# A change to a kernel

A Trainium2 kernel in raw Bass. Each change is traced through the code before it is run; then its result is given, and at the end why.

## The inputs

From the reference program:

~~~python
D_MODEL = 1024
BATCH = 1
SEQ = 512
DEPTH = 1
DEC_BATCH = 8
DEC_SEQ = 16
PAST_LEN = 512
CHUNK = 64
D_CONV = 1024
CONV_W = 3
N_RET_HEADS = 4
RET_DK = 256
RET_DV = 512
D_RET_QK = N_RET_HEADS * RET_DK
D_RET_V = N_RET_HEADS * RET_DV
D_FF = 2816
ROPE_BASE = 10000.0
LN_EPS = 1e-5
GN_EPS = 1e-6
ALPHA = (2 * DEPTH) ** 0.25
BETA = (8 * DEPTH) ** -0.25
SPLITS = (D_CONV, D_CONV, D_CONV, D_RET_QK, D_RET_QK, D_RET_V, D_RET_V, D_MODEL, D_MODEL)
D_IN = sum(SPLITS)
kernel_name = "hybrid_shortconv_retention_macaron_deepnorm_step"
_drawn_inputs = setup_inputs
def setup_inputs(seed: int = 0) -> dict:
    key = jax.random.key(seed)
    ks = jax.random.split(key, 24)
    f32 = jnp.float32
    def nrm(k, shape, scale):
        return jax.random.normal(k, shape, f32) * scale
    def gain(k):
        return 1.0 + nrm(k, (DEPTH, D_MODEL), 0.02)
    def bias(k):
        return nrm(k, (DEPTH, D_MODEL), 0.02)
    col_scale = jnp.concatenate([
        jnp.full((n,), BETA if i in (2, 5) else 1.0, f32) for i, n in enumerate(SPLITS)])
    return {
        "x_prompt": nrm(ks[0], (BATCH, SEQ, D_MODEL), 1.0),
        "x_sample": nrm(ks[1], (DEC_BATCH, DEC_SEQ, D_MODEL), 1.0),
        "cache_conv": nrm(ks[2], (DEPTH, DEC_BATCH, CONV_W - 1, D_CONV), 1.0),
        "state_ret": nrm(ks[3], (DEPTH, DEC_BATCH, N_RET_HEADS, RET_DK, RET_DV), 1.0),
        "ln1_g": gain(ks[4]),
        "ln1_b": bias(ks[5]),
        "ffn1_w_up": nrm(ks[6], (DEPTH, D_MODEL, 2 * D_FF), D_MODEL ** -0.5),
        "ffn1_w_down": nrm(ks[7], (DEPTH, D_FF, D_MODEL), BETA * D_FF ** -0.5),
        "w_in": nrm(ks[8], (DEPTH, D_MODEL, D_IN), D_MODEL ** -0.5) * col_scale,
        "conv_w": nrm(ks[9], (DEPTH, CONV_W, D_CONV), CONV_W ** -0.5),
        "w_conv_br": nrm(ks[10], (DEPTH, D_CONV, D_MODEL), BETA * D_CONV ** -0.5),
        "w_ret_br": nrm(ks[11], (DEPTH, D_RET_V, D_MODEL), BETA * D_RET_V ** -0.5),
        "w_out": nrm(ks[12], (DEPTH, D_MODEL, D_MODEL), BETA * D_MODEL ** -0.5),
        "ln2_g": gain(ks[13]),
        "ln2_b": bias(ks[14]),
        "ffn2_w_up": nrm(ks[15], (DEPTH, D_MODEL, 2 * D_FF), D_MODEL ** -0.5),
        "ffn2_w_down": nrm(ks[16], (DEPTH, D_FF, D_MODEL), BETA * D_FF ** -0.5),
        "ln3_g": gain(ks[17]),
        "ln3_b": bias(ks[18]),
    }
def setup_inputs(seed=0):
    import zlib
    import numpy as np
    out = dict(_drawn_inputs(seed))
    spreads = {}
    factors = {'ln2_g': 2.717, 'ln2_b': 2.836, 'ln3_g': 2.875, 'ln3_b': 2.903}
    for name, (base, spread) in spreads.items():
        noise = np.random.default_rng([zlib.crc32(name.encode()), seed]).standard_normal(out[name].shape)
        drawn = base * np.exp(spread * noise) if base else spread * noise
        out[name] = __import__('jax').numpy.asarray(drawn.astype(out[name].dtype))
    for name, factor in factors.items():
        out[name] = (out[name] * factor).astype(out[name].dtype)
    return out
~~~

## The kernel

This version passes the check below. Parts that the changes do not touch are left out, as marked.

~~~python
from contextlib import ExitStack
import concourse.bass as bass
import numpy as np
from concourse import mybir
D = 1024
NP, NS_, TS = 512, 8, 16
NT = NP + NS_ * TS
TT = NT // 128
PT = NP // 128
HALF = NT // 2
KT = D // 128
D_FF = 2816
# ... lines 13 to 15 left out
H, DK, DV = 4, 256, 512
PAST_LEN = 512
ALPHA = 2.0 ** 0.25
LN_EPS, GN_EPS = 1e-5, 1e-6
ROPE_BASE = 10000.0
EARLY = 3
FIRST_UNITS = 3
FIRST_HI = 4
# ... lines 24 to 26 left out
LEAD = 1
X_PIECES = [(half, range(k, k + 2)) for half in range(2) for k in range(0, KT, 2)]
NSPL = 3
# ... lines 30 to 43 stand in the diff
PROJ = QUAD_START[1]
PROJ_BANKS = 2 * 4 + 3 * QUADS + 2 * TT * len(GROUPS) + 2 * TT + 2 * 4
HEADS_BANKS = PROJ_BANKS + 3 * len(PROJECTIONS) + 1 + 2 * 2 + 2 * KT
def stage_of(n):
    return sum(n >= at for at in QUAD_START[1:])
def local(n):
    return n - QUAD_START[stage_of(n)]
def ffn_index(n):
    return n if n < QUADS else n - len(PROJECTIONS)
def banks_of(n):
# ... lines 54 to 61 stand in the diff
    return 4 + sum(is_gate(p) for p in range(q + 1))
GATES = gates_made(len(PROJECTIONS) - 1) + 2
HT_S, HT_M, HT_Q, HT_K, HT_G, HT_W = 0, 512, 640, 768, 773, 776
class Count:
    def __init__(self, at=0):
        self.at = at
    def __call__(self, more=0):
# ... lines 69 to 71 left out
    def add(self, k=1):
        self.at += k
A11, S12, A12, S3, A22, S4 = range(6)
SLOT = {A11: 0, S12: 1, A12: 3, S3: 4, A22: 5, S4: 6}
def operand_order(stage):
    order = [(0, what) for what in range(6)]
    quads, group = QUAD_COUNT[stage], QUAD_GROUP[stage]
# ... lines 79 to 91 left out
def chain_order(stage):
    order = []
    quads, group = QUAD_COUNT[stage], QUAD_GROUP[stage]
# ... lines 95 to 122 left out
def build_layer(nc, a):
# ... lines 124 to 126 left out
    with ctx:
        def sb(name, shape, dt=f32):
            return ctx.enter_context(nc.sbuf_tensor(name, shape, dt))
        def sem(name):
            return ctx.enter_context(nc.semaphore(name))
# ... lines 132 to 142 left out
        mv = sb("mv", [128, TT + 1, 2])
        stats = sb("stats", [128, TT + 1, 12])
        rt = sb("rt", [128, 4, TT + 1])
        convw = sb("convw", [128, 3, KT])
        ones = sb("ones", [128, HALF], f32r)
        odd_even = sb("odd_even", [128, 2])
# ... lines 149 to 154 stand in the diff
            def __init__(self, at=slab):
                self.at = at
            def take(self, name, shape, dt=f32):
                at = self.at
                self.at += -(-4 * int(np.prod(shape[1:])) // 32) * 32
                assert self.at <= end, (name, self.at, end)
                return nc.alloc_sbuf_tensor_at(name, shape, dt, offset=at)
            def level_with(self, other_at):
                self.at += (other_at - self.at) % LEVEL
# ... lines 164 to 187 left out
        def result_tile(q):
            return ccbuf if PROJECTIONS[q][0] == "cc" else ctp[q % 2]
        hm = Region()
        cos, sin = hm.take("cos", [128, NT]), hm.take("sin", [128, NT])
        ht = hm.take("ht", [128, HT_W])
        state = hm.take("state", [128, 4, 2 * DV])
        og_at = hm.at
# ... lines 195 to 198 left out
        qx = hm.take("qx", [128, 2, 144])
        gate_r = Region(xh_at).take("gate_r", [128, KT, NT])
        mix = Region(xl_at).take("mix", [128, KT, NT])
# ... lines 202 to 209 stand in the diff
        SC0 = [0, 512, 896, 1152, 1280]
        rot_at = hm.at
        ogt = Region(hm.at).take("ogt", [128, 1280])
        sc = hm.take("sc", [128, 1424])
        rot = Region(rot_at).take("rot", [128, 2, NT])
        on = Region(hm.at).take("on", [128, 5, DV])
        qkr = Region(hm.at)
        q_raw, k_raw = qkr.take("q_raw", [128, 2, NT]), qkr.take("k_raw", [128, 2, NT])
# ... lines 218 to 229 stand in the diff
        cm = Region(sums_at)
        zh, zl = cm.take("zh", [128, KT, NT], f32r), cm.take("zl", [128, KT, NT], f32r)
        ps = ctx.enter_context(nc.psum_tensor("ps", [128, 8, 512], f32))
# ... lines 233 to 248 left out
        psum_full, psum_free = sem("psum_full"), sem("psum_free")
# ... lines 250 to 260 left out
        dve_step = sem("dve_step")
# ... lines 262 to 266 left out
        x_kept, x_low = sem("x_kept"), sem("x_low")
        z_ready = sem("z_ready")
        root_asked = sem("root_asked")
# ... lines 270 to 275 stand in the diff
        z_saved, y_out, conv_out, sp_out = sem("z_saved"), sem("y_out"), sem("conv_out"), sem("sp_out")
        mean_made, y_done = sem("mean_made"), sem("y_done")
        ones_made = sem("ones_made")
        block = ctx.enter_context(nc.Block())
        def cols(k, w, of):
            return of[:, k * w:(k + 1) * w]
# ... lines 282 to 291 left out
        def tiles_of(v):
            return v[:, :, :].rearrange("p (m h) c -> p m (h c)", h=2)
# ... lines 294 to 297 left out
        def pair(b):
            return ps[:, b:b + 2, 0:HALF]
        def two(v):
            return v.rearrange("p (a b) -> p a b", a=2)
        def one(v):
            return v.rearrange("p o k -> p (o k)")
        def gated_parts(n):
            dp, pt = (n // 2, n % 2) if n < 4 else (n - 4, None)
            dvs = slice(2 * dp, 2 * dp + 2)
            if n < 4:
                def part(t):
                    return t[:, dvs, 256 * pt:256 * pt + 256].rearrange("p k (t r) -> p t k r", t=2)
                tmp = ogt[:, 512 * pt:512 * pt + 512].rearrange("p (t k r) -> p t k r", t=2, k=2)
                return part(ogh), part(ogl), tmp, part(sg)
# ... lines 312 to 319 stand in the diff
        def _(sync):
            ck, qk = Count(), Count()
            def load(n):
                for _ in range(n):
                    c = ck.at
                    if c >= NSPL:
                        sync.wait_ge(chunk_used, c - NSPL + 1)
                    if c in SPLIT:
                        sync.dma_start(raw[:, c % NSPL, halves[0]], a["weights"][c][:, halves[0]]
                                       ).then_inc(raw_half[SPLIT.index(c)], 16)
                        sync.dma_start(raw[:, c % NSPL, halves[1]], a["weights"][c][:, halves[1]]
                                       ).then_inc(raw_loaded[c % NSPL], 16)
                    else:
                        sync.dma_start(raw[:, c % NSPL, :], a["weights"][c]).then_inc(raw_loaded[c % NSPL], 16)
                    ck.add()
            def load_quad(stage):
# ... lines 336 to 338 left out
                for part, what in ((0, S3), (1, A22)):
# ... lines 340 to 342 left out
                    sync.dma_start(qraw[:, slot, :], a["quads"][2 * n + part]).then_inc(quad_loaded[slot], 16)
# ... lines 344 to 348 left out
            def ffn(k):
# ... lines 350 to 357 left out
                if k == 1:
                    sync.wait_ge(merged_ready, KT)
                    for slot in range(4):
                        sync.wait_ge(state_out[slot], 32 * H)
# ... lines 362 to 371 left out
            def spill(q):
                if not is_spilled(q):
                    return
                what, j = PROJECTIONS[q]
                if is_gate(q):
# ... lines 377 to 382 stand in the diff
                sync.dma_start(dst, tiles_of(ctp[q % 2])).then_inc(spilled[q % 2], 16)
            def projections():
                load(3)
# ... lines 386 to 392 left out
                sync.dma_start(a["gate_c"][:, 0:2, :], yr[:, 0:2, :]).then_inc(gates_saved, 16)
                sync.dma_start(a["gate_r"][:, 0:2, :], yr[:, 2:4, :]).then_inc(gates_saved, 16)
# ... lines 395 to 400 left out
                for p in range(2):
                    sync.wait_ge(spilled[p], 16 * spills(len(PROJECTIONS), p))
                for m in range(0, KT, 2):
                    sync.dma_start(yr[:, m:m + 2, :], a["gate_c"][:, m:m + 2, :]).then_inc(gate_c_in[m // 2], 16)
                load(1)
                sync.wait_ge(gate_made, GATES)
                sync.dma_start(a["gate_r"][:, 6:8, :], tiles_of(ccbuf)).then_inc(last_gates_saved, 16)
# ... lines 408 to 414 stand in the diff
            for n in range(KT // 2):
                ms = slice(2 * n, 2 * n + 2)
                sync.dma_start(gate_r[:, ms, :], a["gate_r"][:, ms, :]).then_inc(gate_r_in[n], 16)
# ... lines 418 to 422 left out
            for half in range(2):
                sync.wait_ge(y_done, TT + half)
                sync.dma_start(cols(half, 512, y_rows(TT - 1)), cols(half, 512, y[:, TT - 1, :])).then_inc(y_out, 16)
            assert (ck.at, qk.at) == (CHUNKS, sum(QUAD_COUNT))
        @block.gpsimd
        def _(pool):
            ck, hk, qk = Count(FIRST_HI), Count(FIRST_HI), Count()
# ... lines 430 to 442 left out
            def low():
# ... lines 444 to 446 left out
                part = slice(0, D)
                if c in SPLIT:
                    n, part = SPLIT.index(c), halves[1]
# ... lines 450 to 520 left out
        def _(pe):
# ... lines 522 to 529 left out
            def mm3(out, lhs, rhs, start, stop, adds=False):
                mm(out, lhs[1], rhs[0], start, False, adds)
                mm(out, lhs[0], rhs[1], False, False, adds)
                return mm(out, lhs[0], rhs[0], False, stop, adds)
# ... lines 534 to 550 left out
            def unit(w_of, x_hi, x_lo, kts, x_wait=None):
                b = bank(2)
                for half in range(2):
                    c = slice(half * HALF, (half + 1) * HALF)
# ... lines 555 to 561 stand in the diff
                          before_k=None):
                for half in range(2):
                    before_half(half)
                    c = slice(half * HALF, (half + 1) * HALF)
                    for u, w_of in enumerate(w_ofs):
                        if before_unit:
                            before_unit(half, u)
                        for k in range(kts):
                            if before_k:
                                before_k(half, u, k)
                            last = mm3(ps[:, (own + 2 * u) % 8 + half, 0:HALF], w_of(k),
                                       (x[0][:, k, c], x[1][:, k, c]), k == 0, k == kts - 1)
                        if half == 1:
                            last.then_inc(psum_full, 2)
                            owed[0] = chunk_each
            def unit_of_halves():
# ... lines 578 to 584 left out
                unit(lambda k: (cols(k, 128, wh[:, s, :]), cols(k, 128, wl[:, s, :])), xh, xl, KT, half_wait)
                owed[0] = True
            def unit_of_chunk(x_hi=xh, x_lo=xl, x_wait=None):
                s = chunk()
                unit(lambda k: (cols(k, 128, wh[:, s, :]), cols(k, 128, wl[:, s, :])), x_hi, x_lo, KT, x_wait)
                owed[0] = True
            def natural(n_chunks, l_hi, l_lo, before=None, ends_stage=False, led=None):
                b0 = bk.at - LEAD if led is not None else bk.at
                def product(s, k, t):
# ... lines 594 to 596 left out
                    last = mm3(ps[:, (b0 + t) % 8, :], (l_hi[:, k, tok], l_lo[:, k, tok]),
# ... lines 598 to 809 left out
            def transposed(srcs, done=True):
                b = bank()
                for k, src in enumerate(srcs):
                    last = nc.tensor.transpose(cols(k, 128, ps[:, b, :]), src, ident[:, :])
                    if owed[0]:
                        owed[0] = False
                        last.then_inc(chunk_used, 1)
                last.then_inc(psum_full, 1)
            def head_wait():
                hd.add()
                pe.wait_ge(head_ready, hd())
            def state_products(group, slots):
                for bb in slots:
                    kc.add()
                    pe.wait_ge(keys_masked, kc())
                    for d in range(2):
                        b = bank()
                        last = mm(ps[:, b, :], km[:, bb, d * 128:(d + 1) * 128],
                                  vp[:, (4 * group + bb) // 2, :], True, True)
                    last.then_inc(psum_full, 2)
            def cross(group, i):
                b = bank()
                for bb in range(4):
                    pe.wait_ge(state_in[bb], i * 48 + 16 * (group + 1))
                for d in range(2):
                    for bb in range(4):
# ... lines 836 to 841 stand in the diff
                last.then_inc(psum_full, 1)
            def head(i):
                u0 = bk.at
                natural(4, xh, xl)
                head_wait()
                for t in range(TT):
                    transposed([rot[:, k, t * 128:(t + 1) * 128] for k in range(2)])
                for j in range(TT):
# ... lines 850 to 853 left out
                    for d in range(2):
                        last = mm3(ps[:, b, at:at + n], (kh[:, d, kt], kl[:, d, kt]),
# ... lines 856 to 866 stand in the diff
                        c = SC0[j] + (t - j) * 128
# ... lines 868 to 886 stand in the diff
                    for j in range(PT):
# ... lines 888 to 893 stand in the diff
                    w_ofs = [lambda k, u=u: (cols(2 * k + u, 128, wh[:, s, :]), cols(2 * k + u, 128, wl[:, s, :]))
                             for u in range(2)]
                    if m == 0:
                        bank(4)
                        by_halves(bk.at - 4, w_ofs, (ogh, ogl), 4, lambda half: head_wait())
# ... lines 899 to 905 left out
            def projections():
# ... lines 907 to 913 left out
                unit_of_chunk(zh, zl, lambda half, k: pe.wait_ge(conv_ready, k + 1))
# ... lines 915 to 929 left out
        def _(act):
            bk, root, ad, sn, hi, kept = (Count() for _ in range(6))
            roles, merged = {}, {}
            def result(ins):
                ad.add()
                ins.then_inc(act_done, 1)
            def copy(out, in_, **kw):
                return nc.scalar.activation(out, in_, ACT.Copy, **kw)
            def full(n=1):
                b = bk.at % 8
                bk.add(n)
                act.wait_ge(psum_full, bk())
                return b
# ... lines 943 to 964 left out
            def x_hi_parts(stage):
                for j, t in enumerate((0, 2, 1, 3)):
                    act.wait_ge(t_summed, 4 * stage + j + 1)
                    copy(th[:, t, :], t32[:, t, :]).then_inc(t_hi, 1)
            def window(ffn):
# ... lines 970 to 984 left out
                if ffn == 0:
                    act.dma_start(z[:, 0:PT, :], a["x_prompt"].rearrange("(t p) d -> p t d", p=128)).then_inc(z_in, 16)
                    act.dma_start(z[:, PT, :], a["x_sample"]).then_inc(z_in, 16)
# ... lines 988 to 994 left out
            def gate(n):
                if stage_of(n) == 1:
                    if is_gate(local(n)):
# ... lines 998 to 1003 stand in the diff
                if m % 2 == 0:
                    act.wait_ge(psum_free, merged[n])
                    act.wait_ge(h_ready, 2 * (m // QUADS + 1) + 2 * (m // 2))
                    nc.scalar.activation(quad_tile(1), c, ACT.Sigmoid).then_inc(sig_made, 1)
                else:
                    at = 2 * (m // 2 % 2)
                    act.wait_ge(h_summed, m // 2 + 1)
                    copy(by_tile(hh[:, at:at + 2, :]), c).then_inc(h_hi, 1)
# ... lines 1012 to 1049 left out
            def roots(c0, c1):
                root.add()
                act.wait_ge(root_asked, root())
                result(nc.scalar.activation(rt[:, 1, c0:c1], rt[:, 0, c0:c1], ACT.Sqrt))
# ... lines 1054 to 1102 left out
                    act.dma_start(raw_tile[:, :, :], a["qk"][i, n]).then_inc(qk_in, 16)
# ... lines 1104 to 1106 left out
            def projections():
# ... lines 1108 to 1119 left out
                for k in range(KT):
                    act.wait_ge(conv_made, k // 2 + 1)
                    copy(zh[:, k, :], yr[:, k, :]).then_inc(conv_hi, 1)
                for m in range(2):
                    unit_gate(tiles_of(ccbuf)[:, m, :])
                for m in range(0, KT, 2):
                    bk.add(4)
                    act.wait_ge(psum_free, bk())
                    act.dma_start(a["mix"][:, m:m + 2, :], yr[:, m:m + 2, :]).then_inc(mix_saved, 16)
                    if m == 0:
# ... lines 1130 to 1133 left out
                        for p in range(2):
                            act.wait_ge(spilled[p], 16 * spills(len(PROJECTIONS), p))
                        qk_load(0)
                        state_load(0, 0)
                        act.dma_start(a["conv_state"], cout[:, :, :, :]).then_inc(conv_out, 16)
            def merge_hi(ms):
# ... lines 1140 to 1150 stand in the diff
                    copy(km[:, bb, :], kp[:, st // 2, :].bitcast(f32),
                         scale=odd_even[:, st % 2:st % 2 + 1]).then_inc(keys_masked, 1)
            def state_store(i, group, slots, use):
                for n, slot in enumerate(slots):
                    act.wait_ge(psum_free, bk(use + 2 * n + 2 - bk.at))
                    act.dma_start(dram_state("ret_sample", group, slot, i),
                                  state[:, slot, :].rearrange("p (k e) -> p k e", k=2)
                                  ).then_inc(state_out[slot], 16)
            def head(i):
                u0 = bk.at
# ... lines 1161 to 1166 left out
                bk.add(U_V)
                for t in range(TT):
                    b = full()
# ... lines 1170 to 1215 stand in the diff
                    act.wait_ge(state_out[slot], i * 32 + 16)
                state_load(i, 0)
                if i == H - 1:
# ... lines 1219 to 1230 left out
            act.wait_ge(sp_out, 16 * H)
# ... lines 1232 to 1255 left out
        def _(dve):
            bk, ad, st, hr, zr, root, lo = (Count() for _ in range(7))
            V = nc.vector
            def step(ins):
                st.add()
                ins.then_inc(dve_step, 1)
            def after():
                dve.wait_ge(dve_step, st())
            def full(n=1):
                b = bk.at % 8
                bk.add(n)
                dve.wait_ge(psum_full, bk())
                return b
            def act_result(n=1):
                ad.add(n)
                dve.wait_ge(act_done, ad())
            def tt(out, x, y, op):
                return V.tensor_tensor(out, x, y, op)
            def split(hi, lo, x):
                step(V.tensor_copy(hi, x))
                after()
                return tt(lo, x, hi.bitcast(f32), ALU.subtract)
# ... lines 1278 to 1345 left out
            def conv_sample(j):
                def seqs(v, m):
                    return tile(v, m)[:, NP:NT].rearrange("p (s r) -> p s r", s=NS_)
                parts = [(seqs(ccbuf, m), seqs(cy, m), cache[:, 2 * j + m, :, :], 2 * j + m) for m in range(2)]
# ... lines 1350 to 1368 left out
            def after_projection(q):
                what, j = PROJECTIONS[q]
                c = result_tile(q)
                dve.wait_ge(psum_free, bk())
                if what == "ch":
# ... lines 1374 to 1379 stand in the diff
                    after()
                    dve.wait_ge(gates_saved, 32)
                    tt(yr[:, 2 * j:2 * j + 2, :], tiles_of(c), tiles_of(cy),
                       ALU.mult).then_inc(conv_made, 1)
            def quad(n):
# ... lines 1385 to 1387 left out
                _, y, w = bank_roles(bk.at % 8)
# ... lines 1389 to 1408 left out
                tt(c[:, 3, :], pu[:, n % 2, 2, :], ps[:, w, 0:HALF], ALU.subtract).then_inc(c22_made, 1)
# ... lines 1410 to 1492 left out
            def down(scale, half, tiles=range(TT), residual=z):
                for t in tiles:
                    b = full()
                    zt = cols(half, 512, z[:, t, :])
# ... lines 1497 to 1509 stand in the diff
                step(tt(t, inv, inv, ALU.mult))
                after()
                step(tt(t, t, rt[:, 0, c0:c1], ALU.mult))
                after()
                step(V.tensor_scalar(t, t, -0.5, 1.5, ALU.mult, ALU.add))
                after()
                step(tt(inv, inv, t, ALU.mult))
                after()
# ... lines 1518 to 1658 left out
            def normalise(b, c, out):
                V.tensor_scalar(out, ps[:, b, :], mv[:, c, 0:1], rt[:, 2, c:c + 1],
                                ALU.subtract, ALU.mult).then_inc(psum_free, 1)
            def signal_head():
                after()
                V.memset(rt[:, 3, 5:6], 0.0).then_inc(head_ready, 1)
            def gated(n):
                b = full()
                _, _, tmp, silu = gated_parts(n)
                if n < 4:
                    tt(tmp, ps[:, b, :].rearrange("p (t k r) -> p t k r", t=2, k=2), silu,
                       ALU.mult).then_inc(psum_free, 1)
                else:
                    tt(tmp.rearrange("p k (s r) -> p k s r", s=NS_),
                       ps[:, b, :].rearrange("p (k s r) -> p k s r", k=2, s=NS_)[:, :, :, 0:TS],
                       silu.rearrange("p k (s r) -> p k s r", s=NS_), ALU.mult).then_inc(psum_free, 1)
            def gated_lo(n):
                act_result()
                hi, lo, tmp, _ = gated_parts(n)
                step(tt(lo, tmp, hi.bitcast(f32), ALU.subtract))
            def head(i):
                u0 = bk.at
# ... lines 1681 to 1687 left out
                split(kh[:, :, :], kl[:, :, :], rot[:, :, :]).then_inc(head_ready, 1)
                for t in range(TT):
                    b = full()
# ... lines 1691 to 1719 stand in the diff
                    step(V.bn_stats(stats[:, c, 0:6], ps[:, banks[c], :]))
                after()
                V.memset(rt[:, 3, 0:1], 0.0)
                for c in range(5):
                    step(V.bn_aggr(mv[:, c, :], stats[:, c, 0:6]))
                after()
# ... lines 1726 to 1740 stand in the diff
                        for d in range(2):
                            b = full()
                            s = cols(d, DV, state[:, slot, :])
# ... lines 1744 to 1775 stand in the diff
                        ins = tt(two(yr[:, m, :]), pair(b), two(yr[:, m, :]), ALU.add)
                    else:
# ... lines 1778 to 1780 left out
                def merge(m):
# ... lines 1782 to 1787 left out
                    tt(yr[:, m, :], yr[:, m, :], mix[:, m, :], ALU.add).then_inc(merged_sum, 1)
                def merge_lo(m):
                    dve.wait_ge(merged_hi, m + 1)
                    tt(xl[:, m, :], yr[:, m, :], xh[:, m, :].bitcast(f32), ALU.subtract).then_inc(merged_ready, 1)
# ... lines 1792 to 1828 left out
def decay_tables():
# ... lines 1830 to 1833 left out
    scale = f(DK ** -0.5)
# ... lines 1835 to 1846 left out
def rope_tables():
    f = np.float32
    half = DK // 2
    inv = (f(ROPE_BASE) ** (-np.arange(half, dtype=f) / f(half))).astype(f)
# ... lines 1851 to 1853 left out
IN_AT = dict(zip(("cb", "cc", "ch", "q", "k", "v", "g", "gc", "gr"),
                 (int(c) for c in np.cumsum([0, D, D, D, H * DK, H * DK, H * DV, H * DV, D]))))
# ... lines 1856 to 1866 stand in the diff
    out = []
    def tiled(w, cols):
        return w.reshape(-1, 128, cols).transpose(1, 0, 2).reshape(128, -1)
    def t_unit(w, c):
        out.append(tiled(w[:, c:c + 128], 128))
# ... lines 1872 to 1889 left out
    for first, units in (("gc", (0, 1)), ("gr", (0, 1, 6, 7))):
        for u in units:
            t_unit(w_in, IN_AT[first] + u * 128)
    for j in range(KT):
# ... lines 1894 to 1901 stand in the diff
        natural(w_out, half * 512, 0, KT)
    ffn(ffn2_up, ffn2_down)
    return np.stack(out)
def kernel(x_prompt, x_sample, cache_conv, state_ret, ln1_g, ln1_b, ffn1_w_up, ffn1_w_down, w_in, conv_w,
# ... lines 1906 to 1935 left out
    nc = bacc.Bacc("TRN2", target_bir_lowering=False, num_devices=1)
    ins = {f"in_{k}": v for k, v in ins.items()}
# ... lines 1938 to 1944 stand in the diff
    r = run_bass_kernel_spmd(nc, [ins], core_ids=[0]).results[0]
    r = {k: r[f"out_{k}"] for k in outs}
# ... lines 1947 to 1949 left out
~~~

## The check

Each version is built for the chip and then run in the instruction-level simulator with its race detector on. The run must end, and the outputs must be finite and agree with the reference within bounds. A version can fail by a data race, a semaphore race, a deadlock, NaN or inf, wrong values, a read of memory that it has not written, or a refusal by the build. The simulator fills memory that was never written with NaN and refuses most reads of bytes that still belong to an earlier tile. The race detector takes semaphore waits and drains, with what follows from them, as order. Queue order serves between TensorE's matmuls and transposes, except in the row-tile case below; on another engine it does not order a compute instruction's write after an earlier compute instruction's read, whatever the distance. It also counts as data races, when nothing orders them, two engines on one PSUM bank and 32-partition quadrant, reads included; two matmuls from different row tiles of one tiling mode into one bank and quadrant; and two Pool instructions in which different Q7 cores both read or both write the same 16 partitions, the cores being counted from each operand's start partition. A wait on an engine's compute instruction covers its earlier compute instructions. Most reads of SBUF or PSUM bytes last written under another tensor's name are refused, padding included.

## Change 1, to the kernel above

~~~diff
--- before.py
+++ after.py
@@ -30,14 +30,16 @@
 FFN_CHUNKS = 4 + FT
 QUADS = 2 * PAIRS
 NQRAW = 2
-HEAD_CHUNKS = 12
+HEAD_CHUNKS = 9
+SWISH_TILES = 3
 GATE_UNITS = 6
 SPLIT_AT = 3
 CHUNKS = 2 * FFN_CHUNKS + GATE_UNITS + KT + H * HEAD_CHUNKS + KT
-HEAD_BANKS = 68
+HEAD_BANKS = 62
 SPLIT = (FFN_CHUNKS + SPLIT_AT, CHUNKS - FFN_CHUNKS + SPLIT_AT)
-PROJECTIONS = [(what, j) for j, gates in enumerate((("gc1", "gr1"), ("gc2", "gr2"), ("gc3",), ()))
-               for what in ("cc", "ch", "q", "k") + gates + ("cb",)]
+PROJECTIONS = [(what, j) for j, more in enumerate((("gc1", "gr1", "s0"), ("gc2", "gr2", "s1"), ("gc3", "s2", "s3"),
+                                                 ("s4", "s5")))
+               for what in ("cc", "ch", "q", "k") + more + ("cb",)]
 QUAD_COUNT = (QUADS, len(PROJECTIONS), QUADS)
 QUAD_START = (0, QUADS, QUADS + len(PROJECTIONS))
 QUAD_GROUP = (4, len(PROJECTIONS), 4)
@@ -54,8 +56,14 @@
     return 4 if n == QUAD_START[2] - 1 else 3
 def is_gate(q):
     return PROJECTIONS[q][0][0] == "g"
+def is_swish(q):
+    return PROJECTIONS[q][0][0] == "s"
+def swishes(q):
+    return sum(is_swish(p) for p in range(q))
+def swish_tiles(n):
+    return [(n, 0), (n, 1)] if n < H else [(2 * (n - H) + m, 2) for m in range(2)]
 def is_spilled(q):
-    return PROJECTIONS[q][0] in ("q", "k") or is_gate(q)
+    return PROJECTIONS[q][0] in ("q", "k") or is_gate(q) or is_swish(q)
 def spills(q, parity):
     return sum(is_spilled(p) for p in range(parity, q, 2))
 def gates_made(q):
@@ -149,6 +157,7 @@
         cache = sb("cache", [128, KT, NS_, 2])
         cout = sb("cout", [128, KT, NS_ + 1, 2])
         yr = z[:, :, :].rearrange("p a b -> p (a b)").rearrange("p (a b) -> p a b", a=KT)
+        swish_sig = yr[:, 6:8, :]
         slab = (nc.sbuf_base + 31) // 32 * 32
         end = nc.sbuf_base + nc.sbuf_bytes_remaining
         class Region:
@@ -202,8 +211,8 @@
         vh_at = hm.at
         vh, vl = hm.take("vh", [128, PT, DV], f32r), hm.take("vl", [128, PT, DV], f32r)
         vs = hm.take("vs", [128, DV])
-        on5 = Region(hm.at).take("on5", [128, DV])
-        kd = hm.take("kd", [128, 2, DK])
+        kd, on5 = Region(hm.at).take("kd", [128, TT, DK]), hm.take("on5", [128, DV])
+        sp = hm.take("sp", [128, 2, DV])
         knh, knl = hm.take("knh", [128, PT, DK], f32r), hm.take("knl", [128, PT, DK], f32r)
         vp, kp = hm.take("vp", [128, 4, DV], f32r), hm.take("kp", [128, 4, DK], f32r)
         km = hm.take("km", [128, 4, DK], f32r)
@@ -218,12 +227,11 @@
         hm.level_with(vh_at)
         sch, scl = hm.take("sch", [128, 1280], f32r), hm.take("scl", [128, 1280], f32r)
         rope = Region(hm.at).take("rope", [128, 2, NT])
-        sk = Region(hm.at)
+        sk = Region(og_at)
         k4 = [sk.take(n, [128, DK], f32r) for n in ("k4h", "k4l")]
         sv = Region(hm.at + 2 * 4 * NT)
         v4 = [sv.take(n, [128, DV], f32r) for n in ("v4h", "v4l")]
         sg = hm.take("sg", [128, 4, NT])
-        sp = hm.take("sp", [128, 2, DV])
         z_kept = Region(sums_at).take("z_kept", [128, TT, D])
         y = Region(sums_at).take("y", [128, TT, D])
         squares = t32[:, :, 0:D]
@@ -270,6 +278,8 @@
         head_ready = sem("head_ready")
         packed = sem("packed")
         keys_masked = sem("keys_masked")
+        swish_sig_made, swish_made, swish_in, k4_made = (
+            sem(n) for n in ("swish_sig_made", "swish_made", "swish_in", "k4_made"))
         conv_ready = sem("conv_ready")
         state_in = [sem(f"state_in{i}") for i in range(4)]
         state_out = [sem(f"state_out{i}") for i in range(4)]
@@ -312,8 +322,8 @@
             at = 1024 if n == 4 else 0
             return (ogh[:, dvs, NP:NT], ogl[:, dvs, NP:NT],
                     ogt[:, at:at + 256].rearrange("p (k r) -> p k r", k=2), sg[:, dvs, NP:NT])
-        U_V, U_SC, U_G, U_O0, U_OP, U_G2 = 0, 10, 14, 18, 19, 23
-        U_O1, U_S1A, U_G3, U_T, U_SP, U_OUT, U_S1B, U_S0 = 25, 26, 30, 32, 38, 40, 44, 60
+        U_V, U_K, U_SC, U_O0, U_OP, U_G, U_T = 0, 5, 10, 14, 15, 19, 21
+        U_O1, U_SP, U_T5, U_S1A, U_OUT, U_S1B, U_S0 = 25, 26, 28, 30, 34, 38, 54
         assert U_S0 == U_S1B + 4 + 2 * KT - 4
         assert U_S0 + 8 == HEAD_BANKS
         @block.sync
@@ -377,6 +387,11 @@
                     sync.wait_ge(gate_made, gates_made(q))
                     at = 2 * int(what[2])
                     dst = a["gate_c" if what[1] == "c" else "gate_r"][:, at:at + 2, :]
+                elif is_swish(q):
+                    sync.wait_ge(swish_made, swishes(q + 1))
+                    (h0, m0), (h1, m1) = swish_tiles(int(what[1]))
+                    dst = (a["swish"][h0, :, m0:m1 + 1, :] if h0 == h1 else
+                           a["swish"][h0:h1 + 1, :, m0, :].rearrange("h p c -> p h c"))
                 else:
                     sync.wait_ge(psum_free, PROJ_BANKS + 3 * (q + 1))
                     dst = a["qk"][j, "qk".index(what)]
@@ -408,7 +423,7 @@
                 load(KT - 3)
             ffn(0)
             projections()
-            load((H - 1) * HEAD_CHUNKS + 8 + 2)
+            load((H - 1) * HEAD_CHUNKS + 5 + 2)
             sync.wait_ge(last_gates_saved, 16)
             sync.wait_ge(mix_saved, 16 * 4)
             sync.wait_ge(psum_full, HEADS_BANKS + (H - 1) * HEAD_BANKS + U_T)
@@ -555,7 +570,7 @@
                     for k in range(kts):
                         if x_wait:
                             x_wait(half, k)
-                        last = mm3(ps[:, b + half, 0:HALF], w_of(k), (x_hi[:, k, c], x_lo[:, k, c]),
+                        last = mm3(ps[:, (b + half) % 8, 0:HALF], w_of(k), (x_hi[:, k, c], x_lo[:, k, c]),
                                    k == 0, k == kts - 1)
                     last.then_inc(psum_full, 1)
             def by_halves(own, w_ofs, x, kts, before_half, chunk_each=False, before_unit=None,
@@ -836,6 +851,8 @@
                         s = 16 * (4 * group + bb)
                         mm(ps[32 * bb:32 * bb + 32, b, :], qx[:, d, s:s + 32], cols(d, DV, state[:, bb, :]),
                            d == 0, False)
+                if group == 0:
+                    pe.wait_ge(psum_free, bk(U_O0 - (U_O0 + 1)))
                 for bb in range(4):
                     s = SC0[4] + 16 * (4 * group + bb)
                     last = mm(ps[32 * bb:32 * bb + 32, b, :], sc[:, s:s + 32], vs[:, :], False, True)
@@ -856,11 +873,9 @@
                                    (qh[:, d, q0:q0 + n], ql[:, d, q0:q0 + n]), d == 0, d == 1)
                     if j != 3:
                         last.then_inc(psum_full, 1)
-                for _ in range(2):
-                    unit_of_chunk()
-                head_wait()
                 assert bk.at - u0 == U_O0
                 cross(0, i)
+                head_wait()
                 for t in range(PT):
                     b = bank()
                     for j in range(t + 1):
@@ -868,19 +883,15 @@
                         last = mm3(ps[:, b, :], (sch[:, c:c + 128], scl[:, c:c + 128]),
                                    (vh[:, j, :], vl[:, j, :]), j == 0, j == t)
                     last.then_inc(psum_full, 1)
-                assert bk.at - u0 == U_G2
-                unit_of_chunk()
-                cross(1, i)
-                assert bk.at - u0 == U_S1A
-                state_products(1, (0, 1))
+                assert bk.at - u0 == U_G
                 unit_of_chunk()
                 assert bk.at - u0 == U_T
-                pe.wait_ge(psum_free, bk(U_O1 + 1 - U_T))
+                pe.wait_ge(psum_free, u0 + U_G)
                 for dp in range(2):
                     for t in range(0, PT, 2):
                         transposed([cols(2 * dp + k, 128, on[:, 1 + t + n, :]) for n in range(2) for k in range(2)])
-                for dp in range(2):
-                    transposed([cols(2 * dp + k, 128, o) for k in range(2) for o in (on[:, 0, :], on5[:, :])])
+                cross(1, i)
+                assert bk.at - u0 == U_SP
                 for d in range(2):
                     b = bank()
                     c = slice(d * 128, (d + 1) * 128)
@@ -888,6 +899,12 @@
                         last = mm3(ps[:, b, :], (knh[:, j, c], knl[:, j, c]), (vh[:, j, :], vl[:, j, :]),
                                    j == 0, j == PT - 1)
                     last.then_inc(psum_full, 1)
+                assert bk.at - u0 == U_T5
+                pe.wait_ge(psum_free, u0 + U_O1 + 1)
+                for dp in range(2):
+                    transposed([cols(2 * dp + k, 128, o) for k in range(2) for o in (on[:, 0, :], on5[:, :])])
+                assert bk.at - u0 == U_S1A
+                state_products(1, (0, 1))
                 assert bk.at - u0 == U_OUT
                 for m in range(4):
                     s = chunk()
@@ -998,6 +1015,12 @@
                         c = result_tile(local(n))
                         act.wait_ge(psum_free, merged[n])
                         nc.scalar.activation(c[:, :, :], c[:, :, :], ACT.Sigmoid).then_inc(gate_made, 1)
+                    elif is_swish(local(n)):
+                        act.wait_ge(psum_free, merged[n])
+                        if swishes(local(n)):
+                            act.wait_ge(swish_made, swishes(local(n)))
+                        nc.scalar.activation(swish_sig, tiles_of(result_tile(local(n))),
+                                             ACT.Sigmoid).then_inc(swish_sig_made, 1)
                     return
                 m = ffn_index(n)
                 c = quad_tile(m % 2)
@@ -1140,11 +1163,10 @@
                 for m in ms:
                     act.wait_ge(merged_sum, m + 1)
                     copy(xh[:, m, :], yr[:, m, :]).then_inc(merged_hi, 1)
-            def pack(i, out, parts):
-                for n, part in enumerate(parts):
-                    for g in range(4):
-                        copy(out[32 * n:32 * n + 32, g, :], part[32 * g:32 * g + 32, :].bitcast(f32)
-                             ).then_inc(packed, 1)
+            def pack(out, n, part):
+                for g in range(4):
+                    copy(out[32 * n:32 * n + 32, g, :], part[32 * g:32 * g + 32, :].bitcast(f32)
+                         ).then_inc(packed, 1)
             def masked_keys(group):
                 for bb in range(4):
                     st = 4 * group + bb
@@ -1170,46 +1192,51 @@
                     result(copy(vh[:, t, :] if t < PT else v4[0][:, :], ps[:, b, :]))
                 result(copy(vs[:, :], ps[:, b, :]))
                 act.wait_ge(table_in, i * 16 + 16)
+                if i:
+                    act.wait_ge(sp_out, i * 16)
                 for t in range(TT):
                     b = full()
-                    if t >= 2:
-                        act.wait_ge(psum_free, bk(-2))
-                    result(copy(kd[:, t % 2, :], ps[:, b, 0:DK], scale=ht[:, HT_K + t:HT_K + t + 1]))
-                act.wait_ge(psum_free, bk())
-                pack(i, vp, (v4[0], v4[1], v4[0]))
-                pack(i, kp, (k4[0], k4[0], k4[1]))
-                act.wait_ge(packed, i * 24 + 24)
-                masked_keys(1)
-                bk.add(U_G - U_SC)
-                def gate(u):
-                    b = full(2)
-                    result(nc.scalar.activation(two(sg[:, u, :]), pair(b), ACT.Sigmoid))
-                gate(0)
-                gate(1)
+                    result(copy(kd[:, t, :], ps[:, b, 0:DK], scale=ht[:, HT_K + t:HT_K + t + 1]))
+                act.wait_ge(psum_free, u0 + U_K)
+                pack(vp, 0, v4[0])
+                pack(vp, 1, v4[1])
+                bk.add(U_O0 - U_SC)
                 full()
                 state_load(i, 1)
+                pack(vp, 2, v4[0])
+                act.wait_ge(packed, i * 24 + 12)
+                act.dma_start(sg[:, 0:SWISH_TILES, :], a["swish"][i]).then_inc(swish_in, 16)
+                act.wait_ge(k4_made, i + 1)
+                pack(kp, 0, k4[0])
                 roots(0, 5)
-                bk.add(U_G2 - U_OP)
-                gate(2)
-                roots(5, 6)
-                bk.add(U_G3 - U_O1)
-                for half in range(2):
-                    act.wait_ge(psum_full, bk(1 + half))
-                    result(nc.scalar.activation(cols(half, HALF, sg[:, 3, :]), ps[:, bk.at % 8 + half, 0:HALF],
-                                                ACT.Sigmoid))
-                bk.add(2)
-                state_store(i, 1, (0, 1), u0 + U_S1A)
-                for n in range(6):
+                bk.add(U_G - U_OP)
+                def gate(half):
+                    b = full()
+                    result(nc.scalar.activation(cols(half, HALF, sg[:, SWISH_TILES, :]), ps[:, b, 0:HALF], ACT.Sigmoid))
+                gate(0)
+                pack(kp, 1, k4[0])
+                gate(1)
+                def gated_hi(n):
                     act.wait_ge(psum_free, bk(1))
                     hi, _, tmp, _ = gated_parts(n)
                     result(copy(hi, tmp))
                     bk.add(1)
-                act.wait_ge(psum_free, bk(U_OUT - U_SP))
+                for n in range(4):
+                    gated_hi(n)
+                roots(5, 6)
+                pack(kp, 2, k4[1])
+                act.wait_ge(packed, i * 24 + 24)
+                masked_keys(1)
+                bk.add(U_T5 - U_O1)
+                for n in range(4, 6):
+                    gated_hi(n)
+                state_store(i, 1, (0, 1), u0 + U_S1A)
+                act.wait_ge(psum_free, u0 + U_T5)
                 act.dma_start(a["ret_prompt"][bass.ds(i, 1)].rearrange("o (k p) e -> p (o k) e", p=128),
                               sp[:, :, :]).then_inc(sp_out, 16)
                 if i < H - 1:
                     qk_load(i + 1)
-                act.wait_ge(psum_full, bk(U_S1B + 4 - U_SP))
+                act.wait_ge(psum_full, u0 + U_S1B + 4)
                 masked_keys(0)
                 state_store(i, 1, (2, 3), u0 + U_S1B)
                 for slot in range(4):
@@ -1374,6 +1401,9 @@
                     step(tt(ccbuf[:, :, :], ccbuf[:, :, :], c[:, :, :], ALU.mult))
                 if what in ("q", "k"):
                     conv_prompt(j, "qk".index(what))
+                if is_swish(q):
+                    dve.wait_ge(swish_sig_made, swishes(q + 1))
+                    tt(tiles_of(c), tiles_of(c), swish_sig, ALU.mult).then_inc(swish_made, 1)
                 if PROJECTIONS[min(q + 1, len(PROJECTIONS) - 1)][0] == "cb":
                     conv_sample(j)
                 if what == "cb":
@@ -1497,13 +1527,18 @@
                     V.scalar_tensor_tensor(out=zt, in0=ps[:, b, :], scalar=scale, in1=cols(half, 512, residual[:, t, :]),
                                            op0=ALU.mult, op1=ALU.add).then_inc(psum_free, 1)
                 dve.wait_ge(psum_free, bk())
-            def inv_root(c0, c1, eps, per=None):
-                var, r, inv, t = mv[:, c0:c1, 1], rt[:, 1, c0:c1], rt[:, 2, c0:c1], rt[:, 3, c0:c1]
+            def ask_root(c0, c1, eps, per=None):
+                var = mv[:, c0:c1, 1]
                 root.add()
                 if per is None:
                     V.tensor_scalar(rt[:, 0, c0:c1], var, eps, None, ALU.add).then_inc(root_asked, 1)
                 else:
                     V.tensor_scalar(rt[:, 0, c0:c1], var, per, eps, ALU.mult, ALU.add).then_inc(root_asked, 1)
+            def inv_root(c0, c1, eps, per=None):
+                ask_root(c0, c1, eps, per)
+                inv_of_root(c0, c1)
+            def inv_of_root(c0, c1):
+                r, inv, t = rt[:, 1, c0:c1], rt[:, 2, c0:c1], rt[:, 3, c0:c1]
                 act_result()
                 step(V.reciprocal(inv, r))
                 after()
@@ -1691,29 +1726,36 @@
                     act_result(1 if t < PT else 2)
                     hi, lo = (vh[:, t, :], vl[:, t, :]) if t < PT else (v4[0][:, :], v4[1][:, :])
                     tt(lo, ps[:, b, :], hi.bitcast(f32), ALU.subtract).then_inc(psum_free, 1)
-                for t in range(TT):
-                    full()
-                    act_result()
+                bk.add(U_SC - U_K)
+                def decayed(j, c0, n, at, more=0):
+                    return tt(sc[:, SC0[j]:SC0[j] + n], ps[:, (u0 + U_SC + min(j, 3)) % 8, c0:c0 + n],
+                              ht[:, at:at + n], ALU.mult)
+                def scores_split(c0, c1):
+                    step(V.tensor_copy(sch[:, c0:c1], sc[:, c0:c1]))
+                    after()
+                    return tt(scl[:, c0:c1], sc[:, c0:c1], sch[:, c0:c1].bitcast(f32), ALU.subtract)
+                full()
+                step(decayed(0, 0, NP, HT_S))
+                full()
+                step(decayed(1, 0, NP - 128, HT_S))
+                act_result(TT)
+                V.memset(mv[:, TT, 0:1], 0.0).then_inc(psum_free, TT)
+                after()
+                step(scores_split(0, SC0[2]))
+                full()
+                step(decayed(2, 0, 256, HT_S))
+                full()
+                step(decayed(3, 128, 128, HT_S))
+                decayed(4, 384, 128, HT_M).then_inc(psum_free, 4)
+                after()
+                scores_split(SC0[2], SC0[4]).then_inc(head_ready, 1)
+                for t in (PT, *range(PT)):
                     hi, lo = (knh[:, t, :], knl[:, t, :]) if t < PT else (k4[0][:, :], k4[1][:, :])
-                    split(hi, lo, kd[:, t % 2, :]).then_inc(psum_free, 1)
-                for j in range(3):
-                    b = full()
-                    n = NP - 128 * j
-                    tt(sc[:, SC0[j]:SC0[j] + n], ps[:, b, 0:n], ht[:, HT_S:HT_S + n],
-                       ALU.mult).then_inc(psum_free, 1)
-                b = full()
-                step(tt(sc[:, SC0[3]:SC0[3] + 128], ps[:, b, 128:256], ht[:, HT_S:HT_S + 128], ALU.mult))
-                tt(sc[:, SC0[4]:SC0[4] + 128], ps[:, b, 384:512], ht[:, HT_M:HT_M + 128],
-                   ALU.mult).then_inc(psum_free, 1)
-                dve.wait_ge(psum_free, bk())
-                after()
-                split(sch[:, :], scl[:, :], sc[:, 0:1280]).then_inc(head_ready, 1)
-                def gate(u):
-                    act_result()
-                    b = full(2)
-                    tt(two(sg[:, u, :]), pair(b), two(sg[:, u, :]), ALU.mult).then_inc(psum_free, 2)
-                gate(0)
-                gate(1)
+                    last = split(hi, lo, kd[:, t, :])
+                    if t == PT:
+                        last.then_inc(k4_made, 1)
+                    else:
+                        step(last)
                 banks = []
                 for c in range(5):
                     banks.append(full())
@@ -1726,15 +1768,41 @@
                 inv_root(0, 5, GN_EPS)
                 for c in range(5):
                     normalise(banks[c], c, on[:, c, :])
-                gate(2)
-                b = full()
-                step(V.bn_stats(stats[:, 5, 0:6], ps[:, b, :]))
-                after()
+                for half in range(2):
+                    act_result()
+                    s, b = cols(half, HALF, sg[:, SWISH_TILES, :]), full()
+                    tt(s, ps[:, b, 0:HALF], s, ALU.mult).then_inc(psum_free, 1)
+                dve.wait_ge(swish_in, 16 * (i + 1))
+                gated(0)
+                gated(1)
+                dve.wait_ge(psum_free, bk())
+                gated_lo(0)
+                after()
+                gated(2)
+                gated_lo(1)
+                after()
+                gated(3)
+                b5 = full()
+                step(V.bn_stats(stats[:, 5, 0:6], ps[:, b5, :]))
+                gated_lo(2)
                 V.memset(rt[:, 3, 5:6], 0.0)
                 step(V.bn_aggr(mv[:, 5, :], stats[:, 5, 0:6]))
                 after()
-                inv_root(5, 6, GN_EPS)
-                normalise(b, 5, on5[:, :])
+                ask_root(5, 6, GN_EPS)
+                gated_lo(3)
+                signal_head()
+                inv_of_root(5, 6)
+                normalise(b5, 5, on5[:, :])
+                if i:
+                    dve.wait_ge(sp_out, i * 16)
+                for d in range(2):
+                    b = full()
+                    V.tensor_copy(sp[:, d, :], ps[:, b, :]).then_inc(psum_free, 1)
+                gated(4)
+                gated(5)
+                gated_lo(4)
+                gated_lo(5)
+                signal_head()
                 def new_state(slots, loads):
                     for slot in slots:
                         dve.wait_ge(state_in[slot], i * 48 + 16 * loads)
@@ -1744,32 +1812,6 @@
                             V.scalar_tensor_tensor(out=s, in0=s, scalar=ht[:, HT_G:HT_G + 1], in1=ps[:, b, :],
                                                    op0=ALU.mult, op1=ALU.add).then_inc(psum_free, 1)
                 new_state((0, 1), 2)
-                for half in range(2):
-                    act_result()
-                    s, b = cols(half, HALF, sg[:, 3, :]), full()
-                    tt(s, ps[:, b, 0:HALF], s, ALU.mult).then_inc(psum_free, 1)
-                dve.wait_ge(psum_free, bk())
-                gated(0)
-                gated(1)
-                gated_lo(0)
-                after()
-                gated(2)
-                gated_lo(1)
-                after()
-                gated(3)
-                gated_lo(2)
-                gated(4)
-                gated_lo(3)
-                signal_head()
-                gated(5)
-                gated_lo(4)
-                gated_lo(5)
-                signal_head()
-                if i:
-                    dve.wait_ge(sp_out, i * 16)
-                for d in range(2):
-                    b = full()
-                    V.tensor_copy(sp[:, d, :], ps[:, b, :]).then_inc(psum_free, 1)
                 def branch(m):
                     b = full(2)
                     if i:
@@ -1856,11 +1898,18 @@
 def quad_chunks(ffn1_up, w_in, ffn2_up):
     out = []
     ffn_columns = [c for p in range(1, PAIRS + 1) for c in (2 * p * 128, 2 * p * 128 + D_FF)]
-    columns = [IN_AT[what[0:2]] + 256 * (int(what[2]) if what[0] == "g" else j) for what, j in PROJECTIONS]
-    for w, cs in ((ffn1_up, ffn_columns), (w_in, columns), (ffn2_up, ffn_columns)):
-        for c in cs:
+    columns = []
+    for what, j in PROJECTIONS:
+        if what[0] == "s":
+            columns.append([IN_AT["g"] + h * DV + m * 128 for h, m in swish_tiles(int(what[1]))])
+        else:
+            c = IN_AT[what[0:2]] + 256 * (int(what[2]) if what[0] == "g" else j)
+            columns.append([c, c + 128])
+    ffn_columns = [[c, c + 128] for c in ffn_columns]
+    for w, pairs in ((ffn1_up, ffn_columns), (w_in, columns), (ffn2_up, ffn_columns)):
+        for cs in pairs:
             for rows in (slice(0, D // 2), slice(D // 2, D)):
-                blocks = [w[rows, c + m * 128:c + (m + 1) * 128].reshape(4, 128, 128) for m in range(2)]
+                blocks = [w[rows, c:c + 128].reshape(4, 128, 128) for c in cs]
                 out.append(np.stack(blocks).transpose(2, 0, 1, 3).reshape(128, D))
     return np.stack(out)
 def weight_chunks(ffn1_up, ffn1_down, w_in, w_conv, w_ret, w_out, ffn2_up, ffn2_down):
@@ -1894,8 +1943,7 @@
         t_unit(w_conv, j * 128)
     for h in range(H):
         natural(w_in, IN_AT["v"] + h * DV, 0, KT)
-        for u in range(4):
-            t_unit(w_in, IN_AT["g"] + h * DV + u * 128)
+        t_unit(w_in, IN_AT["g"] + h * DV + SWISH_TILES * 128)
         for m in range(4):
             out.append(tiled(w_ret[h * DV:(h + 1) * DV, m * 256:(m + 1) * 256], 256))
     for half in range(2):
@@ -1938,7 +1986,7 @@
     args = {k[3:]: nc.dram_tensor(k, v.shape, mybir.dt.float32, kind="ExternalInput").ap() for k, v in ins.items()}
     args |= {k: nc.dram_tensor(f"out_{k}", s, mybir.dt.float32, kind="ExternalOutput").ap() for k, s in outs.items()}
     args["z_scratch"] = nc.dram_tensor("z_scratch", (128, TT, D), mybir.dt.float32, kind="Internal").ap()
-    for name, shape in (("qk", (H, 2, 128, 2, NT)), ("gate_c", (128, KT, NT)), ("gate_r", (128, KT, NT)),
+    for name, shape in (("qk", (H, 2, 128, 2, NT)), ("swish", (H, 128, SWISH_TILES, NT)), ("gate_c", (128, KT, NT)), ("gate_r", (128, KT, NT)),
                         ("mix", (128, KT, NT))):
         args[name] = nc.dram_tensor(f"{name}_scratch", shape, mybir.dt.float32, kind="Internal").ap()
     build_layer(nc, args)
~~~

### Trace

1. Hunks in order.
- Constants: `HEAD_CHUNKS` 12 to 9, `HEAD_BANKS` 68 to 62, six swish projections s0..s5.
- Helpers: `is_swish`, `swishes`, `swish_tiles`; spilling includes swish.
- Buffers: `swish_sig` is a view of z; `kd` grows to TT tiles over `on5` and `sp`; `sk` (`k4h`, `k4l`) moves from `hm.at` to `og_at`; `sp` moves earlier.
- Semaphores: four added.
- Head bank offsets U_* renumbered.
- Sync: swish spill to DRAM, head load count.
- PE: `(b + half) % 8`, cross/transposes/state products reordered, psum_free waits.
- ACT: swish sigmoid, split packs, swish load into `sg`, gates by halves, `gated_hi`.
- DVE: swish product, scores split in pieces, bulk PSUM release, `ask_root`/`inv_of_root`.
- Host: weight chunks, DRAM scratch.

2. Counts. PROJECTIONS has 8+8+8+7 = 31 entries against 25 before. Head chunks: v, gate units and outputs were 4+4+4; now 4+1+4 = 9, and `weight_chunks` emits 4, one gate unit, four. The load of `5 + 2` replaces `8 + 2`, three fewer. Banks: U_S0 = 38+4+16-4 = 54 and 54+8 = 62. Closed by the two asserts.

3. Do pair accesses run over bank 7? The projections move later indices by 18, even, and 62 is even, so pairs keep their parity. The gate unit now starts at 19, odd; PE uses `(b + half) % 8`, and ACT and DVE take one `full()` per half. Closed.

4. Swish projection. ACT writes `swish_sig` after `psum_free`, waiting `swish_made` for the previous one; DVE waits `swish_sig_made` at `swishes(q + 1)`, then increments `swish_made`; sync waits the same count before the spill. For s0 that is 1, 1, 1; for s5, 6, 6, 6. ACT waits on all `spilled` before head loads, so `a["swish"][i]` is written before it is read. `yr[:, 6:8, :]` is later written by `conv_made` for j = 3, after s5. That s5's projection runs `conv_sample`, and an `after()` precedes the cb product. The wait that frees z for this early write is left out.

5. Is `kd` safe over `on5` and `sp`? It needs 5*1024 = 5120 bytes; `on5` plus `sp` give 2048+4096 = 6144. ACT waits `sp_out` for i > 0 before writing. DVE reads all of `kd` and passes several `after()` calls before writing `on5` and `sp`. Total space is unchanged apart from levelling: `kd` previously took 2048, `on5` takes 2048 now, and `sp` only moves. Closed.

6. Can K and score banks deadlock? V is 0..4, K 5..9, scores 10..13. Score 13 falls on relative bank 5, the first K bank. DVE consumes scores 10 and 11, then `act_result(TT)` and the memset release all five K banks before it needs score 13. ACT makes the five `kd` results without needing those releases. In `cross(0)`, PE's wait is `bk(-1)` = u0+14, which covers `decayed(4)`; it also covers `vs`, since DVE had waited for it with `act_result(2)`. Closed.

7. `sg`. The DMA fills tiles 0..2. `v4` lies 5120 bytes in, on tile 2 and part of tile 3. ACT waits `packed >= i*24 + 12`, the three vp packs, before the DMA. So `v4` is read out first; DVE waits `swish_in` before `gated(0)`. Closed.

8. ACT bank count: 19, two gates to 21 = U_T; four `gated_hi` wait 22..25; then `bk.add(3)` gives 28; two more wait 29 and 30. Thus `qk_load(i + 1)` over `on` comes after both sample transposes have been consumed, although its own wait names only 28. ACT results run hi(0)..hi(3), then the root; DVE consumes lo(0), lo(1), lo(2), lo(3), then `inv_of_root`. Matched. head_ready is raised four times a head and PE waits four times.

9. Now `k4` at `og_at`. `sk = Region(og_at)` takes `k4h` at bytes 0..1023 and `k4l` at 1024..2047 from `og_at`. Lines 195 to 198, which place `ogh` and `ogl`, are left out; the name `og_at`, taken as `hm.at` just before them, indicates that the `og` pair starts there. `ogh` has rows of NT = 640 floats per value tile, and `part(t)` is `t[:, dvs, 256 * pt:256 * pt + 256]`. With `ogh` first, gated part 0 writes bytes 0..1023 of tile 0, exactly `k4h`, and part 1 writes bytes 1024..2047, exactly `k4l`.

10. Are all `k4` reads over before `gated_hi`? `pack(kp, 0, k4[0])` precedes `roots(0, 5)` and `pack(kp, 1, k4[0])` lies between `gate(0)` and `gate(1)`. DVE's `act_result()` for the second gate covers that pack, and `gated(0)` releases PSUM only later, so `gated_hi(0)` is ordered after both reads of `k4h`. For `k4l` the code is:
`for n in range(4): gated_hi(n)`
`roots(5, 6)`
`pack(kp, 2, k4[1])`
The only pack of `k4[1]` comes after `gated_hi(1)` has written `ogh` on its bytes.

11. Is this a race or an ordered wrong read? DVE issues `ask_root(5, 6)` after `gated_lo(2)`, which waits for hi(0)..hi(2). ACT's `roots(5, 6)` waits for that ask. So the write of hi(1) is completed before the pack on every schedule. The pack, in head 0 already, reads as `k4l` bytes last written as `ogh`. No later write restores them. Were `ogl` placed first instead, `gated_lo(1)` would cover the same bytes, also before the ask. Without the name check, kp's low keys would be gated outputs and the sample states wrong.

12. Weighing. Projections, banks, semaphores, `kd` and `sg` close on printed lines. The ordered read of `k4l` after `ogh` has taken its bytes is met in head 0, and does not depend on the schedule; it rests only on the unseen placement of `ogh` at `og_at`. The forecast is a refused read of another tensor's data.

Verdict before the run: it reads memory that it has not written, or goes out of bounds (chance of passing: 22 in 100).

### Result

The version failed with a data race.

~~~text
RaceCondition: Single-core race (core 0)
READ(stats) without proper synchronization with prior op WRITE(stats) which is DVE instruction #892, but this READ is only synchronized with DVE instructions through #890.
Prior Instruction I-18735 : DVE BNStats wait:S[psum_full]>=286 out=[dt.float32@stats_set+60:[[72, 128], [1, 6]]] in=[dt.float32@ps_set+2560:[[4096, 128], [1, 512]]]  update:S[dve_step]++1
Current Instruction I-18739 : DVE BNStatsAggregate out=[dt.float32@mv_set+10:[[12, 128], [1, 2]]] in=[dt.float32@stats_set+60:[[72, 128], [1, 6]]]  update:S[dve_step]++1
~~~

## Trying a fix

The message names `stats` row 5: the first `BNStats` is DVE #892, and the `BNStatsAggregate` reading its six floats is ordered only through #890. Before it, `gated_lo(1)` is #890, its `after()` waits for it, and `gated(3)` is #891. The change replaced the `after()` between the two by `gated_lo(2)`, whose `act_result()` waits for ScalarE, not for the `bn_stats`; DVE queue order is no completion. A repair must wait on `dve_step` before `bn_aggr`; an `after()` behind `gated_lo(2)` does so and keeps the interleaving. The five-row loop still has its own. Step 11's read comes later, behind `ask_root(5, 6)`, so this stop does not refute it. The overlap is likely, though the placing is unprinted: `pack(kp, 2, k4[1])` moves before `gate(1)`, whose result DVE awaits before `gated(0)`.

~~~diff
--- before.py
+++ after.py
@@ -1216,4 +1216,5 @@
                 gate(0)
                 pack(kp, 1, k4[0])
+                pack(kp, 2, k4[1])
                 gate(1)
                 def gated_hi(n):
@@ -1225,5 +1226,4 @@
                     gated_hi(n)
                 roots(5, 6)
-                pack(kp, 2, k4[1])
                 act.wait_ge(packed, i * 24 + 24)
                 masked_keys(1)
@@ -1786,4 +1786,5 @@
                 step(V.bn_stats(stats[:, 5, 0:6], ps[:, b5, :]))
                 gated_lo(2)
+                after()
                 V.memset(rt[:, 3, 5:6], 0.0)
                 step(V.bn_aggr(mv[:, 5, :], stats[:, 5, 0:6]))
~~~

The added wait counts the `bn_stats` step, so the aggregate reads finished statistics; it waits for nothing later than `gated_lo(2)`. Moving the pack changes no semaphore total: `packed` still reaches 24 a head, and `k4_made` is already waited for. DVE's wait on the second gate then orders all `kp` packs before `gated_hi(0)`. The remaining risk is a later fault in head 0 or in the carry into head 1, which the run never reached; passing is more likely than not. Chance of passing: 77 in 100.

The patched version passed the check.

The pass confirms that a wait on `dve_step` before `bn_aggr` ends the reported race, so the patch cures it; the patched version was not run on a chip. A drain, or a wait that covers a later VectorE instruction, would have ordered the read as well, so the try's "must wait on `dve_step`" is too strict. The added `after()` gives up only the freedom of the `memset` and the aggregate to start before `gated_lo(2)` ends; the moved pack now also stands before `gate(1)` in ScalarE's queue. The moved `pack(kp, 2, k4[1])` was not run alone, so step 11's overlap, a guess at the left-out placing of `ogh`, stays unproven.

## Why change 1 failed

The deciding rule is the check's: semaphore waits and drains are order, while queue position on VectorE is not. `step` only increments `dve_step`; the wait is `after()`. Before the change an `after()` stood directly behind the `bn_stats` and protected the read.

On trn2 the Trainium skill's Vector page says the per-op DRAIN is no data-visibility fence and reports stale same-engine reads, but also that one intervening DVE op removed them. Two intervene here, so harm on a chip is unclear.

The trace in hindsight. Step 8's matching of ACT results holds, but it stopped short: it never tested the dependency of `bn_aggr` on `bn_stats` within DVE. The diff prints the old `after()` being removed, with `gated_lo(2)` in its place, and `gated_lo` is printed with `act_result()` and `step` but no `after()`.

Steps 9 to 11 pointed to a second hazard, `k4l` packed after `gated_hi(1)`. In the patched version the pack precedes `gate(1)`, so the hazard cannot arise there. No run tested whether the old order would be refused; that rests on `ogh` starting at `og_at`. It could not have been met first: the pack follows `roots(5, 6)`, which waits for `ask_root`, which DVE issues after the faulty `bn_aggr`. Step 12 had not seen the faulty `bn_aggr`, so its verdict named another kind of failure than the one met. Its statement that the semaphores close on printed lines was false, and for the projections it passed over the left-out wait that step 4 names.

To carry over. When an edit interleaves other work into a same-engine producer and consumer pair on an engine other than TensorE, check that some wait or drain still orders the consumer after the producer, directly or through another engine: a wait on another engine's result for earlier data, or an instruction in between, does not do so in the race check.
